# A change to a kernel

A Trainium2 kernel in raw Bass. Each change is traced through the code before it is run; then its result is given, and at the end why.

## The inputs

From the reference program:

~~~python
D_MODEL = 1024
BATCH = 1
SEQ = 256
DEPTH = 1
DEC_BATCH = 1
DEC_SEQ = 1024
PAST_LEN = 128
D_MIX = D_MODEL
POOL_WIDTH = D_MIX // 2
POOL_WINDOWS = (2, 4, 8, 16)
POOL_GROUP = POOL_WIDTH // len(POOL_WINDOWS)
MLSTM_WIDTH = D_MIX - POOL_WIDTH
MLSTM_HEADS = 4
MLSTM_HEAD_DIM = MLSTM_WIDTH // MLSTM_HEADS
CHUNK = 128
N_GATE_COLS = 4 * MLSTM_HEADS
OFF_POOL = 0
OFF_Q = OFF_POOL + POOL_WIDTH
OFF_K = OFF_Q + MLSTM_WIDTH
OFF_V = OFF_K + MLSTM_WIDTH
OFF_O = OFF_V + MLSTM_WIDTH
OFF_G = OFF_O + MLSTM_WIDTH
P_IN = OFF_G + N_GATE_COLS
N_GROUPS = 4
EXPERTS_PER_GROUP = 8
N_EXPERTS = N_GROUPS * EXPERTS_PER_GROUP
TOP_K_INNER = 2
D_EXPERT = D_MODEL // 2
MOE_BLOCK = 128
EPS = 1e-6
kernel_name = "hymba_pool_mlstm_hmoe_encoder"
_drawn_inputs = setup_inputs
def setup_inputs(seed: int = 0) -> dict:
    key = jax.random.key(seed)
    ks = jax.random.split(key, 20)
    f32 = jnp.float32
    nrm = lambda k, shape, s: jax.random.normal(k, shape, f32) * s
    H = MLSTM_HEADS
    i_bias = nrm(ks[6], (DEPTH, 2 * H), 0.1)
    f_bias = jnp.tile(jnp.linspace(3.0, 6.0, H, dtype=f32), 2)[None, :] + nrm(ks[7], (DEPTH, 2 * H), 0.1)
    return {
        "x_prompt": nrm(ks[0], (BATCH, SEQ, D_MODEL), 1.0),
        "x_sample": nrm(ks[1], (DEC_BATCH, DEC_SEQ, D_MODEL), 1.0),
        "norm1_g": 1.0 + nrm(ks[2], (DEPTH, D_MODEL), 0.05),
        "w_in": nrm(ks[3], (DEPTH, D_MODEL, P_IN), D_MODEL ** -0.5),
        "pool_w": nrm(ks[4], (DEPTH, len(POOL_WINDOWS), POOL_GROUP, POOL_GROUP), POOL_GROUP ** -0.5),
        "pool_scale": 1.0 + nrm(ks[5], (DEPTH, POOL_WIDTH), 0.1),
        "gate_b": jnp.concatenate([i_bias, f_bias], axis=-1),
        "head_norm_g": 1.0 + nrm(ks[8], (DEPTH, MLSTM_WIDTH), 0.05),
        "w_out": nrm(ks[9], (DEPTH, D_MIX, D_MODEL), D_MIX ** -0.5),
        "norm2_g": 1.0 + nrm(ks[10], (DEPTH, D_MODEL), 0.05),
        "router_group_w": nrm(ks[11], (DEPTH, D_MODEL, N_GROUPS), D_MODEL ** -0.5),
        "router_group_b": nrm(ks[12], (DEPTH, N_GROUPS), 0.01),
        "router_expert_w": nrm(ks[13], (DEPTH, D_MODEL, N_GROUPS, EXPERTS_PER_GROUP), D_MODEL ** -0.5),
        "router_expert_b": nrm(ks[14], (DEPTH, N_GROUPS, EXPERTS_PER_GROUP), 0.01),
        "expert_w_gate": nrm(ks[15], (DEPTH, N_EXPERTS, D_MODEL, D_EXPERT), D_MODEL ** -0.5),
        "expert_w_up": nrm(ks[16], (DEPTH, N_EXPERTS, D_MODEL, D_EXPERT), D_MODEL ** -0.5),
        "expert_w_down": nrm(ks[17], (DEPTH, N_EXPERTS, D_EXPERT, D_MODEL), D_EXPERT ** -0.5),
        "final_norm_g": 1.0 + nrm(ks[18], (D_MODEL,), 0.05),
    }
def setup_inputs(seed=0):
    import zlib
    import numpy as np
    out = dict(_drawn_inputs(seed))
    spreads = {}
    factors = {'router_group_b': 3.399, 'router_expert_b': 3.554}
    for name, (base, spread) in spreads.items():
        noise = np.random.default_rng([zlib.crc32(name.encode()), seed]).standard_normal(out[name].shape)
        drawn = base * np.exp(spread * noise) if base else spread * noise
        out[name] = __import__('jax').numpy.asarray(drawn.astype(out[name].dtype))
    for name, factor in factors.items():
        out[name] = (out[name] * factor).astype(out[name].dtype)
    return out
~~~

## The kernel

This version passes the check below. Parts that the changes do not touch are left out, as marked.

~~~python
from contextlib import ExitStack
import numpy as np
import concourse.bass as bass
from concourse import mybir
F32 = mybir.dt.float32
F32R = mybir.dt.float32r
BF16 = mybir.dt.bfloat16
I32 = mybir.dt.int32
ALU = mybir.AluOpType
ACT = mybir.ActivationFunctionType
AX = mybir.AxisListType
P = 128
KB = 1024
EPS = 1e-6
MASKED = -1e30
def build(nc, x_prompt, x_sample, norm1_g, w_in, pool_w, pool_scale, gate_b, head_norm_g, w_out,
# ... lines 17 to 21 left out
    NT = T // P
    C0 = S0 // P
    KD = D // P
    NG = pool_w.shape[1]
    WINDOWS = (2, 4, 8, 16)
    H = head_norm_g.shape[1] // P
    PW, MW = NG * P, H * P
# ... lines 29 to 37 left out
    assert (NT, KD, NG, H, KF, E) == (10, 8, 4, 4, 4, 32) and D == 1024
# ... lines 39 to 50 left out
    def at(name, off, shape, dt):
        return nc.alloc_sbuf_tensor_at(name, shape, dt, offset=off)
# ... lines 53 to 65 left out
    edge = const("edge", [P, NG, 16])
    wpool = const("wpool", [P, NG, P])
    pscale = const("pscale", [P, NG])
# ... lines 69 to 87 left out
    ROWS = top[0]
    inter_rows = const("inter_rows", [P, T])
    negm_rows = const("negm_rows", [P, T])
    mixf = at("mixf", ROWS, [P, 2, KD, P], F32)
    rt = at("rt", ROWS + 8 * KB, [P, 512], F32)
    sentinel = at("sentinel", ROWS, [80, E * CAP // 80], I32)
    slot_ramp_i = at("slot_ramp_i", ROWS + 8 * KB, [P, P + 1], I32)
# ... lines 95 to 104 left out
    xT_lo = at("xT_lo", X0 + 40 * KB, [P, KD, T], F32R)
    W0 = X0 + 80 * KB
    w_hi = at("w_hi", W0, [P, 4, KD, P], F32R)
    w_lo = at("w_lo", W0 + 16 * KB, [P, 4, KD, P], F32R)
    w_st = at("w_st", W0 + 32 * KB, [P, 2, KD, P], F32)
    Q0 = W0 + 40 * KB
    qT = at("qT", Q0, [P, H, T], F32)
    kT = at("kT", Q0 + 20 * KB, [P, H, T], F32)
    v = at("v", Q0 + 40 * KB, [P, NT, H, P + 1], F32)
    PADW = 8 + S0 + 8 + S1 + 8
    pos = [8, 16 + S0]
    u_ext = at("u_ext", Q0, [P, NG, PADW], F32)
    ps_a = at("ps_a", Q0 + 4 * NG * PADW, [P, PADW], F32)
    ps_b = at("ps_b", Q0 + 4 * (NG + 1) * PADW, [P, PADW], F32)
    A0 = Q0 + 4 * (NG + 2) * PADW
    x_in = at("x_in", A0, [P, 3, D], F32)
    xn = at("xn", A0 + 12 * KB, [P, 2, D], F32)
    g1_b = at("g1_b", A0 + 20 * KB, [P, D], F32)
    junk = at("junk", A0 + 24 * KB, [P, D], F32)
    g_i, g_f, g_e, g_b, g_m = (at(n, A0 + 5 * KB * i, [64, T], F32)
                               for i, n in enumerate(("g_i", "g_f", "g_e", "g_b", "g_m")))
    V0 = Q0 + 40 * KB + 4 * NT * H * (P + 1)
    ev = at("ev", V0, [P, 4, 512], F32)
    END = V0 + 8 * KB
    assert END <= nc.sbuf_usable_end, (END, nc.sbuf_usable_end, R0)
    h_fb = at("h_fb", X0, [P, 2, NT, MW], F32)
    wo_hi = at("wo_hi", X0 + 40 * KB, [P, KD, D], F32R)
    state = at("state", X0 + 72 * KB, [P, 2, H, P + 1], F32)
    dn = at("dn", X0 + 77 * KB, [P, 2, H], F32)
    rdn = at("rdn", X0 + 77 * KB + 64, [P, 2, H], F32)
    wo_lo = at("wo_lo", W0, [P, KD, D], F32R)
    W_ST = W0 + 32 * KB
    ROWS2 = ROWS + 5 * KB
    WGT_F, QI_F, WGT_B, QI_B, KEY_B = range(5)
    stages = [[(at(f"stage{i}", off, [P, 5, 2, P], F32), 0, 5)] for i, off in enumerate((V0, ROWS, ROWS2, W_ST))]
    stages.append([(at("stage4a", V0 + 5 * KB, [P, 3, 2, P], F32), 0, 3), (at("stage4b", W_ST + 5 * KB, [P, 2, 2, P], F32), 3, 5)])
    def stage_part(st, j):
        tile, first, _ = next(x for x in stages[st] if x[1] <= j < x[2])
        return tile[:, j - first, :, :]
    N_FAR = 4
    first_units = at("first_units", X0 + 40 * KB, [P, KD, T], F32)
    units = [at(f"units{i}", Q0 + 6 * KB * i if i < 3 else V0, [P, H // 2, 6, P], F32) for i in range(4)]
    def unit_part(n, j):
        pair, idx = j % H // 2, 2 * (j // H) + j % 2
        if n < N_FAR:
            t = 2 * n + pair
            return first_units[:, idx, t * P:(t + 1) * P]
        return units[(n - N_FAR) % 4][:, pair, idx, :]
    c_off = [Q0]
    def cbuf(name, shape, dt=F32):
# ... lines 155 to 162 stand in the diff
    x1 = at("x1", END - 4 * NT * D, [P, NT, D], F32)
    g2_b = at("g2_b", X0 + 72 * KB, [P, D], F32)
    og = at("og", X0 + 20 * KB, [P, 2, H, P], F32)
    sq_c = at("sq_c", X0 + 36 * KB, [P, D], F32)
    assert c_off[0] <= END - 4 * NT * D
    m_off = [X0]
    def mbuf(name, shape, dt=F32):
        off = m_off[0]
        m_off[0] += (int(np.prod(shape[1:])) * 4 + 31) // 32 * 32
        return at(name, off, shape, dt)
    NST, NRG = 12, 6
    gx = mbuf("gx", [P, 2, D])
    yo = mbuf("yo", [P, 2, D])
    sg = mbuf("sg", [P, F])
    hh = mbuf("hh", [P, F])
    e_st = mbuf("e_st", [P, NST, 2, 512])
    e_hi = mbuf("e_hi", [P, NRG, 2, 512], F32R)
    e_lo = mbuf("e_lo", [P, NRG, 2, 512], F32R)
    ex_hi = mbuf("ex_hi", [P, 2, KD, P], F32R)
    ex_lo = mbuf("ex_lo", [P, 2, KD, P], F32R)
    ht_hi = mbuf("ht_hi", [P, 2, KF, P], F32R)
    ht_lo = mbuf("ht_lo", [P, 2, KF, P], F32R)
    rows_to = mbuf("rows_to", [P, NT * E + 1], I32)
    row_of = mbuf("row_of", [P, 2], I32)
    row_to = mbuf("row_to", [P, 2], I32)
    assert m_off[0] <= END - 4 * NT * D
    w_rows = at("w_rows", ROWS, [2 * NT, P], F32)
    w_row = at("w_row", ROWS + KB, [P, 2], F32)
    gf_b = at("gf_b", ROWS + 4 * KB, [P, D], F32)
    N_ADDED = 5
    def spare(slot):
        return e_st[:, slot, :, :].rearrange("p a n -> p (a n)")
# ... lines 195 to 201 left out
    psum = nc.alloc_psum_tensor("psum", [P, 8, 512], F32)
    def two(i):
        return psum[:, i:i + 2, :]
    ctx = ExitStack()
    with ctx:
# ... lines 207 to 230 left out
        num_ready, kv_ready, rdn_done, state_done, h_done = (
            sem(n) for n in ("num_ready", "kv_ready", "rdn_done", "state_done", "h_done"))
        wo_load = [sem(f"wo_load{i}") for i in range(2)]
        wohi_done, wolo_done = sem("wohi_done"), sem("wolo_done")
        c_in = [sem(f"c_in{i}") for i in range(2)]
        xc_in = [sem(f"xc_in{i}") for i in range(2)]
        hsum_done, hss_done, hroot_done, hrecip_done, hn_done, hT_ready, mixf_done, mixhi_done, mixlo_done = (
            sem(n) for n in ("hsum_done", "hss_done", "hroot_done", "hrecip_done", "hn_done", "hT_ready", "mixf_done",
                             "mixhi_done", "mixlo_done"))
        out_ready, x1_done, x1root_done, xn2_done, x1T_ready, x1T_done, logits_ready, logits_taken = (
            sem(n) for n in ("out_ready", "x1_done", "x1root_done", "xn2_done", "x1T_ready", "x1T_done", "logits_ready",
# ... lines 242 to 249 left out
        ehi_done, elo_done, piece_used, no_row, gx_zero, ext_ready, exhi_done, exlo_done = (
            sem(n) for n in ("ehi_done", "elo_done", "piece_used", "no_row", "gx_zero",
                             "ext_ready", "exhi_done", "exlo_done"))
# ... lines 253 to 263 left out
        U, G, U_LAST, O, K, Q, VV = 0, NG - 1, NG, NG + 1, NG + 1 + H, NG + 1 + 2 * H, NG + 1 + 3 * H
        NSL = VV + H
        COL = {U: 0, U_LAST: (NG - 1) * P, Q: PW, K: PW + MW, VV: PW + 2 * MW, O: PW + 3 * MW}
# ... lines 267 to 271 left out
        proj += [("u", U + c, NS + half) for half in range(2) for c in range(NG - 1)]
        proj += [("g", G, s) for s in range(NS)]
        proj += [("u", U + c, s) for s in range(1, NS) for c in range(NG - 1)]
# ... lines 275 to 280 left out
        N_FIRST = 2 * (NG - 1)
# ... lines 282 to 300 left out
        for n, (kind, m, s) in enumerate(proj):
            if kind == "o":
                ring.append(("o", m - O, s))
            for g in mixer_after.get(n, ()):
# ... lines 305 to 310 left out
        NU = 2 * NT
# ... lines 312 to 324 left out
        def units_signalled(i, upto=NU):
            return sum(unit_signals(n) for n in range(upto) if unit_sem(n) == i)
        def complete_after(t):
            return 2 * (C0 if t < C0 else max(t, NT - 1 + C0 - t) + 1)
        order = sorted(range(NT), key=complete_after)
        wo_at = dict(zip((4, 5, 7, 9, 11, 13, 15, 16), range(KD)))
# ... lines 331 to 361 left out
        def pe_sum(t):
            return two((0, 2, 6, 4)[ON_PE.index(t) % 4])
# ... lines 364 to 375 left out
        def _(sp):
# ... lines 377 to 466 left out
            def wo_in(i):
                if i >= 2:
                    sp.wait_ge(wolo_done, i - 1)
                sp.dma_start(w_st[:, i % 2, :, :].rearrange("p k n -> p (k n)"),
                             w_out[0, i * P:(i + 1) * P, :]).then_inc(wo_load[i % 2], 16)
            def mixer_in(i):
                t = order[i]
                if i >= 2:
                    sp.wait_ge(mixlo_done, i - 1)
                sp.dma_start(mixf[:, i % 2, 0:NG, :], pooled_dram[:, t * P:(t + 1) * P]
                             .rearrange("(g p) n -> p g n", p=P)).then_inc(c_in[i % 2], 16)
                sp.dma_start(og[:, i % 2, :, :], ogate_dram[:, t * P:(t + 1) * P]
                             .rearrange("(g p) n -> p g n", p=P)).then_inc(c_in[i % 2], 16)
            def x_again(i):
                t = order[i]
                if i >= 2:
                    sp.wait_ge(x1_done, i - 1)
                sp.dma_start(x1[:, t, :], tokens(t, x_prompt, x_sample)).then_inc(xc_in[i % 2], 16)
            for i in range(3):
                block_in(i)
            for i in range(NB):
                if i == N_EARLY - 2:
                    for m in (NSL - 2, NSL - 1):
                        slice_in(m)
                block_out(i)
                if i + 2 < N_EARLY and i >= 1:
                    block_in(i + 2)
                if i == N_EARLY - 1:
                    for j in range(N_EARLY, N_EARLY + 4):
                        block_in(j)
                elif i >= N_EARLY and i + 4 < NB:
                    block_in(i + 4)
                for n in range(N_FAR - 1):
                    if i == blocks_with(2 * n + 2)[0]:
                        if n == 0:
                            for st in range(3):
                                sp.wait_ge(blk_out[st], stage_signals(st, N_EARLY))
                        sp.wait_ge(proj_ready, NPROJ + 2 * n + 2)
                        unit_load(n)
            sp.wait_ge(proj_ready, NPROJ + NT)
            unit_load(N_FAR - 1)
            for st in range(5):
                sp.wait_ge(blk_out[st], stage_signals(st, NB))
            for n in range(N_FAR, NU):
                unit_load(n)
                if N_FAR + 1 <= n < N_FAR + 3:
                    wo_in(n - N_FAR - 1)
# ... lines 514 to 523 stand in the diff
            sp.dma_start(g2_b[:, :], norm2_g[0:1, :].broadcast_to([P, D])).then_inc(norms_in, 16)
            x_again(1)
            for i in range(2, NT):
                mixer_in(i)
                x_again(i)
            def piece_in(piece, src, d2):
                number, slot, _, _ = piece
                wait(sp, elo_done, number - NST + 1)
                dst = e_st[:, slot, :, :]
                sp.dma_start(dst if d2 else dst.rearrange("p a n -> p (a n)"), src).then_inc(e_load[slot], 16)
            def gu_in(i, c):
                w = expert_w_up if c % 2 else expert_w_gate
                kk = 2 * (c // 2)
                piece_in(gu_piece(i, c), w[0, bass.ds(expert_at(i), 1), :, :]
                         .rearrange("a (p k) n -> p (a k) n", k=KD)[:, kk:kk + 2, :], True)
            def down_in(piece, e, c):
                piece_in(piece, expert_w_down[0, bass.ds(expert_at(e), 1), :, :]
                         .rearrange("a (p k) n -> p (a k) n", k=KF)[:, c, :], False)
            sp.wait_ge(hss_done, NT)
            sp.wait_ge(mixf_done, NT)
            for c in range(4):
                gu_in(0, c)
            sp.wait_ge(out_ready, NT)
            sp.wait_ge(x1root_done, NT)
            for i in range(2):
                sp.wait_ge(xn2_out[i], 32 * (NT // 2))
            for c in range(4, 6):
                gu_in(0, c)
            sp.wait_ge(gx_load[0], 16)
            for c in range(6, 8):
                gu_in(0, c)
            for i in range(2):
                sp.wait_ge(list_out[i], 16 * NT)
# ... lines 557 to 596 left out
        def _(pool):
# ... lines 598 to 639 left out
            for i in range(NT):
                pool.tensor_copy(token_parts[:, i, 0:1], slot_ramp_i[:, P:P + 1])
                pool.memset(token_parts[:, i, 1:2], float(order[i])).then_inc(pool_step, 1)
# ... lines 643 to 661 left out
            def entries_out(i):
                pool.wait_ge(slots_done, 2 * i + 2)
                for k in range(2):
                    pool.indirect_dma_start(
                        out=list_dram, out_offset=bass.IndirectOffsetOnAxis(ap=slot_i[:, i, k:k + 1], axis=0),
                        in_=entry[:, order[i], k:k + 1], in_offset=None).then_inc(list_out[i % 2], 16)
            for i, t in enumerate(order):
# ... lines 669 to 712 left out
            def add_rows(t):
                pool.dma_start(x1[:, t, :], y_dram[t * P:(t + 1) * P, :], accum_op=ALU.add).then_inc(rows_added[t], 16)
# ... lines 715 to 766 left out
        def _(pe):
            def product3(out, a, b, start, stop):
                (a_hi, a_lo), (b_hi, b_lo) = a, b
                pe.matmul(out, a_hi, b_hi, start=start, stop=False)
                pe.matmul(out, a_hi, b_lo, start=False, stop=False)
                return pe.matmul(out, a_lo, b_hi, start=False, stop=stop)
# ... lines 773 to 826 left out
            for n, (kind, m, s) in enumerate(proj):
# ... lines 828 to 831 left out
                for k in range(KD):
                    last = product3(psum[:, n % 4, 0:length], (w_hi[:, m % 4, k, :], w_lo[:, m % 4, k, :]),
# ... lines 834 to 837 left out
                for t in transposed_after.get(n, ()):
                    x_transposes(t)
                for g in mixer_after.get(n, ()):
# ... lines 841 to 843 left out
                if kind == "o" and n + 1 < NPROJ and proj[n + 1][0] == "k":
                    pe.wait_ge(ev_full, place["a", NG - 1, 2] + 1)
                    pe.wait_ge(rows_ready, 1)
                    for c in range(NT):
                        for kind, row in enumerate((g_m, g_i, g_b)):
                            o = (c % 3) * 108 + kind * 36
                            last = pe.transpose(psum[:, 4 + c // 3, o:o + 36], row[0:36, c * P:(c + 1) * P],
                                                ident[0:36, 0:36])
                    last.then_inc(turned, 1)
                    for r in range(2 * H):
                        last = pe.matmul(psum[:, 7, 256 + r * NT:256 + (r + 1) * NT], one_row(32 * (r // H) + r % H), mlast[:, :],
                                         start=True, stop=True)
                    last.then_inc(dec_ready, 1)
            for t in range(NT):
                n = NPROJ + t
                for i in blocks_with(t):
                    block_scores(i)
                if t == 0:
                    pe.wait_ge(wlo_done, NSL)
                bank_free(pe, n)
                for k in range(KD):
                    tok = slice(t * P, (t + 1) * P)
                    last = product3(psum[:, n % 4, :], (xT_hi[:, k, tok], xT_lo[:, k, tok]),
                                    (w_hi[:, :, k, :], w_lo[:, :, k, :]), k == 0, k == KD - 1)
                last.then_inc(proj_ready, 1)
            def unit_rows(n):
                step, d, ck = unit(n)
                pe.wait_ge(unit_in[unit_sem(n)], units_signalled(unit_sem(n), n + 1))
                if n >= 2:
                    pe.wait_ge(h_done, n - 1)
                    wait(pe, state_done, states_kept(n - 1))
                for h in range(H):
                    out = psum[:, 4 * (n % 2) + h // 2, (h % 2) * (P + 1):(h % 2 + 1) * (P + 1)]
                    if not from_zero(step):
# ... lines 878 to 883 stand in the diff
                        last = pe.matmul(psum[:, 4 * (n % 2) + 2 + h // 2, (h % 2) * (P + 1):(h % 2 + 1) * (P + 1)],
                                         keys, v[:, ck, h, :], start=True, stop=True)
                if carries(step):
                    last.then_inc(kv_ready, 1)
            def h_transposes(i):
                pe.wait_ge(hn_done, i + 1)
# ... lines 890 to 896 stand in the diff
            pe.wait_ge(v_ones, 1)
# ... lines 898 to 904 stand in the diff
                if half == 0 and first == 0:
                    pe.wait_ge(mixlo_done, t + 1)
                    if t >= 2:
# ... lines 908 to 914 stand in the diff
            def x1_transposes(t):
                pe.wait_ge(x1_done, t + 1)
                if t >= 1:
                    pe.wait_ge(x1T_done, t)
                for k in range(KD):
                    last = pe.transpose(psum[:, 5 + k // 4, (k % 4) * P:(k % 4 + 1) * P], x1[:, order[t], k:D:KD],
                                        ident[:, :])
                last.then_inc(x1T_ready, 1)
            def router(t):
                pe.wait_ge(x1T_done, t + 1)
                if t >= 1:
                    pe.wait_ge(logits_taken, t)
                    pe.wait_ge(slots_done, 2 * t)
                else:
                    pe.wait_ge(rw_done, 1)
                for k in range(KD):
                    last = pe.matmul(psum[:, 7, 0:NL], x1T[:, k, :], rw[:, k, :], start=(k == 0), stop=(k == KD - 1))
                last.then_inc(logits_ready, 1)
            def ranks(t):
                pe.wait_ge(chosen_done, t + 1)
                for t2 in range(t):
# ... lines 936 to 953 stand in the diff
                    ranks(t - 2)
                if t >= 1:
                    x1_transposes(t - 1)
                if 1 <= t and t + 2 < NT:
                    h_transposes(t + 2)
                out_rows(t, 1, 0, 3)
                if t >= 1:
                    router(t - 1)
                out_rows(t, 1, 3, KD)
                if t == 0:
                    h_transposes(2)
            out_rows(NT - 1, 0, 0, 4)
            ranks(NT - 3)
            x1_transposes(NT - 2)
            out_rows(NT - 1, 0, 4, KD)
            router(NT - 2)
            out_rows(NT - 1, 1)
            keep_busy(4)
            x1_transposes(NT - 1)
            ranks(NT - 2)
            keep_busy(3)
            router(NT - 1)
            keep_busy(18)
            ranks(NT - 1)
            pe.wait_ge(slots_done, 2 * NT - 1)
            for t in range(NT):
                last = pe.matmul(psum[:, 7, 200:204], one_hot_rows[:, t, :], token_parts[:, t, :], start=(t == 0),
                                 stop=(t == NT - 1))
            last.then_inc(totals_ready, 1)
            for t in range(NT):
                last = pe.matmul(psum[:, 5, 0:E], onesb[:, :], chosen[:, t, :], start=(t == 0), stop=(t == NT - 1))
            last.then_inc(totals_ready, 1)
# ... lines 986 to 990 left out
            def ex_transposes(i, b):
                pe.wait_ge(gx_load[b], slot_loads(i, b))
                wait(pe, exlo_done, 2 * i)
                for half in range(2):
                    for k in range(4 * half, 4 * half + 4):
                        last = pe.transpose(psum[:, 2 + half, (k % 4) * P:(k % 4 + 1) * P], gx[:, b, k:D:KD], ident[:, :])
                    last.then_inc(ext_ready, 1)
            def gate_up(i, b):
                wait(pe, h_ready, i)
                for c in range(8):
# ... lines 1001 to 1004 left out
                    for kk in range(2):
                        k = 2 * (c // 2) + kk
                        last = product3(psum[:, c % 2, :], (ex_hi[:, b, k, :], ex_lo[:, b, k, :]),
                                        (e_hi[:, r, kk, :], e_lo[:, r, kk, :]), k == 0, k == KD - 1)
                    last.then_inc(piece_used, 1)
            def down(piece, i, b, turned=None):
# ... lines 1011 to 1013 left out
                for c in range(4):
                    number, _, r, _ = piece(c)
                    pe.wait_ge(elo_done, number + 1)
                    for half in range(2):
                        last = product3(psum[:, 4 + half, :], (ht_hi[:, b, c, :], ht_lo[:, b, c, :]),
                                        (e_hi[:, r, half, :], e_lo[:, r, half, :]), c == 0, c == 3)
                    last.then_inc(piece_used, 1)
                    if turned is not None and c == 1:
# ... lines 1022 to 1048 left out
            def first_row_part(j):
# ... lines 1050 to 1054 left out
                for half in range(2):
                    c = slice(512 * half, 512 * half + 512)
                    pe.matmul(pe_sum(t)[:, half, :], ident[:, :], x1[:, t, c], start=True, stop=False)
            def second_row_part(j):
# ... lines 1059 to 1061 left out
                for half in range(2):
                    c = slice(512 * half, 512 * half + 512)
                    last = pe.matmul(pe_sum(t)[:, half, :], ident[:, :], spare(slot)[:, c], start=False, stop=True)
# ... lines 1065 to 1077 left out
        def _(act):
# ... lines 1079 to 1088 left out
            def x_part(t):
                act.wait_ge(xt_ready, t + 1)
                b = 4 + 2 * (t % 2)
                for half in range(2):
                    ins = act.activation(xT_hi[:, 4 * half:4 * half + 4, t * P:(t + 1) * P],
                                         psum[:, b + half, :].rearrange("p (k n) -> p k n", k=4), ACT.Copy)
# ... lines 1095 to 1109 left out
            def take(n):
# ... lines 1111 to 1115 left out
                if kind == "u":
                    g = min(m, NG - 1)
# ... lines 1118 to 1136 left out
                for m2 in parts_after.get(n, ()):
# ... lines 1138 to 1143 left out
                for g in mixer_after.get(n, ()):
# ... lines 1145 to 1190 left out
                if t + 2 < NT:
                    x_root(t + 2)
            for n in range(N_FIRST, NPROJ):
                take(n)
                for i in blocks_after(n):
                    block_weights(i)
            for t in range(NT):
                for i in blocks_with(t):
                    block_weights(i)
                act.wait_ge(proj_ready, NPROJ + t + 1)
                src = psum[:, (NPROJ + t) % 4, :].rearrange("p (h n) -> p h n", h=H)
                if t == 0:
                    act.wait_ge(v_ones, 1)
                act.activation(v[:, t, 0:H - 1, 0:P], src[:, 1:H, :], ACT.Copy)
                act.activation(v[:, t, H - 1, 0:P], src[:, 0, :], ACT.Copy).then_inc(v_took, 1)
            def head_squares(i):
                t = order[i]
                act.wait_ge(hsum_done, i + 1)
                for h in range(H):
                    ins = act.activation(h_fb[:, 1, t, h * P:(h + 1) * P], h_fb[:, 0, t, h * P:(h + 1) * P],
                                         ACT.Square, accum_out=hstat[:, 0, i, h:h + 1])
                ins.then_inc(hss_done, 1)
            def head_roots(first, stop):
                act.wait_ge(hss_done, stop)
                act.activation(hstat[:, 1, first:stop, :], hstat[:, 0, first:stop, :], ACT.Sqrt, bias=epsc[:, :],
                               scale=1.0 / P).then_inc(hroot_done, 1)
            def norm_heads(i):
                act.wait_ge(hrecip_done, max(i, 1))
                t = order[i]
                for h in range(H):
                    ins = act.activation(h_fb[:, 0, t, h * P:(h + 1) * P], h_fb[:, 0, t, h * P:(h + 1) * P], ACT.Copy,
                                         scale=hstat[:, 1, i, h:h + 1])
# ... lines 1223 to 1229 stand in the diff
                act.activation(mix_hi[i % 2][:, :, :], mixf[:, i % 2, :, :], ACT.Copy).then_inc(mixhi_done, 1)
            for n in range(NU):
                step, d, ck = unit(n)
                act.wait_ge(rdn_done, n + 1)
                for h in range(H):
                    ins = act.activation(h_fb[:, d, ck, h * P:(h + 1) * P],
                                         psum[:, 4 * (n % 2) + h // 2, (h % 2) * (P + 1):(h % 2) * (P + 1) + P], ACT.Copy,
                                         scale=rdn[:, n % 2, h:h + 1])
                ins.then_inc(h_done, 1)
                if n == 6:
                    head_squares(0)
                elif n == 8:
                    head_squares(1)
                elif n == 10:
                    head_roots(0, 2)
                elif n in (12, 14):
                    norm_heads((n - 12) // 2)
                i = wo_at.get(n)
                if i is not None:
# ... lines 1249 to 1255 stand in the diff
                if i >= 1:
                    act.wait_ge(x1root_done, i)
                link(act.activation(sq_c[:, :], x1[:, order[i], :], ACT.Square, accum_out=stat[:, 2, i:i + 1]))
                act.activation(stat[:, 3, i:i + 1], stat[:, 2, i:i + 1], ACT.Sqrt, bias=epsc[:, :],
                               scale=1.0 / D).then_inc(x1root_done, 1)
            def x1T_part(i):
                act.wait_ge(x1T_ready, i + 1)
                if i >= 1:
                    act.wait_ge(logits_ready, i)
                for half in range(2):
                    ins = act.activation(x1T[:, 4 * half:4 * half + 4, :],
                                         psum[:, 5 + half, :].rearrange("p (k n) -> p k n", k=4), ACT.Copy)
                ins.then_inc(x1T_done, 1)
            def hi_part(piece):
                number, slot, r, loads = piece
                act.wait_ge(e_load[slot], 16 * loads)
                wait(act, piece_used, number - NRG + 1)
                act.activation(e_hi[:, r, :, :], e_st[:, slot, :, :], ACT.Copy).then_inc(ehi_done, 1)
            head_squares(2)
            head_roots(2, 3)
            head_squares(3)
            head_roots(3, 4)
            norm_heads(2)
            for t in range(NT + 1):
                if t == NT:
                    x1T_part(t - 1)
                if t >= 1:
                    second_root(t - 1)
                if t + 1 < NT:
                    mix_hi_part(t + 1)
                if 1 <= t < NT:
                    x1T_part(t - 1)
# ... lines 1288 to 1299 left out
            def ex_hi_part(i, b):
                for half in range(2):
                    act.wait_ge(ext_ready, 2 * i + 1 + half)
                    act.activation(ex_hi[:, b, 4 * half:4 * half + 4, :],
                                   psum[:, 2 + half, :].rearrange("p (k n) -> p k n", k=4),
# ... lines 1305 to 1368 left out
        def _(dve):
# ... lines 1370 to 1378 left out
            def x_part(t):
                dve.wait_ge(xhi_done, t + 1)
                b = 4 + 2 * (t % 2)
                for half in range(2):
                    k = slice(4 * half, 4 * half + 4)
                    ins = dve.tensor_tensor(xT_lo[:, k, t * P:(t + 1) * P],
                                            psum[:, b + half, :].rearrange("p (k n) -> p k n", k=4),
# ... lines 1386 to 1418 left out
            def pool_group(g):
                w = WINDOWS[g]
                dve.wait_ge(act_took, act_results(last_use[g if g < NG - 1 else U_LAST]))
                wait(dve, pooled, g)
                src, bufs, r = u_ext[:, g, :], (ps_a, ps_b), 1
                link(dve.tensor_tensor(ps_a[:, 1:PADW], src[:, 0:PADW - 1], src[:, 1:PADW], ALU.add))
                lo, hi, cur = 1, PADW, 0
                while 2 * r < w:
                    lo, hi = lo + r, hi - r
                    link(dve.tensor_tensor(bufs[1 - cur][:, lo:hi], bufs[cur][:, lo - r:hi - r],
                                           bufs[cur][:, lo + r:hi + r], ALU.add))
# ... lines 1430 to 1458 left out
            def gates_in(s, n):
# ... lines 1460 to 1463 left out
                dve.tensor_scalar(g_i[:, a:a + length], psum[0:64, n % 4, 0:length], gbias[:, 0:1], None, ALU.add)
                dve.tensor_scalar(g_f[:, a:a + length], psum[64:P, n % 4, 0:length], gbias[:, 1:2], None,
                                  ALU.add).then_inc(gates_took, 1)
            def gate_rows():
# ... lines 1468 to 1473 left out
                for c in range(NT):
                    ins = dve.tensor_tensor_scan(g_f[:, c * P:(c + 1) * P], g_b[:, c * P:(c + 1) * P],
                                                 zero_row[:, :], 0.0, ALU.add, ALU.add)
                link(ins)
            def gate_rows_stabilised():
# ... lines 1479 to 1484 left out
                for a, b in ((0, S0), (S0, T)):
                    ins = dve.tensor_tensor_scan(g_m[:, a:b], g_b[:, a:b], g_e[:, a:b], 0.0, ALU.add, ALU.max)
                link(ins)
                m_end = ends(g_m)
                for a, b in ((0, C0), (C0, NT)):
                    dve.tensor_tensor(mprev[:, a + 1:b], m_end[:, a:b - 1], b_end[:, a:b - 1], ALU.add)
# ... lines 1491 to 1520 left out
            for n, (kind, m, s) in enumerate(proj):
# ... lines 1522 to 1525 left out
                for m2 in parts_after.get(n, ()):
# ... lines 1527 to 1537 left out
                if n + 1 == last_use[NG - 2]:
                    gate_rows_stabilised()
                if n + 1 == last_use[U_LAST]:
                    dve.wait_ge(edges_done, N_EDGE)
                    for g in range(NG):
# ... lines 1543 to 1548 left out
            def heads_out(n):
                step, d, ck = unit(n)
                b = 4 * (n % 2)
                num = psum[:, b:b + 2, 0:2 * (P + 1)].rearrange("p b (h n) -> p b h n", h=2)
                low = cols[:, ck, 1, d * H:(d + 1) * H].rearrange("p (b h) -> p b h", b=2)
                den = dn[:, n % 2, :].rearrange("p (b h) -> p b h", b=2)
                dve.wait_ge(num_ready, n + 1)
                wait(dve, h_done, n - 1)
                link(dve.tensor_tensor(den, num[:, :, :, P], low, ALU.max))
                link(dve.scalar_tensor_tensor(out=den, in0=num[:, :, :, P], scalar=-1.0, in1=den, op0=ALU.mult,
                                              op1=ALU.max))
                dve.reciprocal(rdn[:, n % 2, :], dn[:, n % 2, :]).then_inc(rdn_done, 1)
                if not carries(step):
                    return
                dve.wait_ge(kv_ready, states_kept(n + 1))
                gained = psum[:, b + 2:b + 4, 0:2 * (P + 1)].rearrange("p b (h n) -> p b h n", h=2)
                if from_zero(step):
                    ins = dve.tensor_copy(state[:, d, :, :].rearrange("p (b h) n -> p b h n", b=2), gained)
                else:
                    for h in range(H):
                        old = state[:, d, h, :]
                        ins = dve.scalar_tensor_tensor(out=old, in0=old,
                                                       scalar=decay[:, d * H + h, step:step + 1],
                                                       in1=gained[:, h // 2, h % 2, :], op0=ALU.mult, op1=ALU.add)
                ins.then_inc(state_done, 1)
            def head_sum(i):
                t = order[i]
                dve.wait_ge(h_done, complete_after(t))
                dve.tensor_tensor(h_fb[:, 0, t, :], h_fb[:, 0, t, :], h_fb[:, 1, t, :], ALU.add).then_inc(hsum_done, 1)
            def head_reciprocal(part, first, stop):
                dve.wait_ge(hroot_done, part)
                dve.reciprocal(hstat[:, 1, first:stop, :], hstat[:, 1, first:stop, :]).then_inc(hrecip_done, 1)
            def mix(i):
                b = i % 2
# ... lines 1583 to 1589 stand in the diff
            def mix_lo_part(i):
                b = i % 2
                dve.wait_ge(mixhi_done, i + 1)
                dve.tensor_tensor(mix_lo[b][:, :, :], mixf[:, b, :, :], mix_hi[b][:, :, :].bitcast(F32),
                                  ALU.subtract).then_inc(mixlo_done, 1)
# ... lines 1595 to 1610 stand in the diff
                    head_reciprocal(1, 0, 2)
            for i in range(summed, NT):
                head_sum(i)
            def residual(i):
                b, t = i % 2, order[i]
# ... lines 1616 to 1622 stand in the diff
                link(dve.reciprocal(stat[:, 3, i:i + 1], stat[:, 3, i:i + 1]))
                if i >= 2:
                    dve.wait_ge(xn2_out[b], 32 * (i // 2))
                if i == 0:
                    dve.wait_ge(norms_in, 32)
                dve.scalar_tensor_tensor(out=xn2[:, b, :], in0=x1[:, t, :], scalar=stat[:, 3, i:i + 1],
                                         in1=g2_b[:, :], op0=ALU.mult, op1=ALU.mult).then_inc(xn2_done, 1)
            lg, el = rt[:, 16:16 + GR], rt[:, 16 + GR:16 + NL]
            gtop, gr, etop, er, etop2, er2 = (rt[:, 52 + i:53 + i] for i in range(6))
            eq, oh_g, oh_e = rt[:, 60:68], rt[:, 68:72], rt[:, 72:88]
            esel, esel2 = rt[:, 88:96], rt[:, 96:104]
            emask, both, prod, rank = rt[:, 128:160], rt[:, 160:224], rt[:, 224:288], rt[:, 288:320]
            slot_f = rt[:, 320:322]
            def first_max(values, n, top, key, one_hot):
                link(dve.tensor_reduce(top, values, AX.X, ALU.max))
                link(dve.scalar_tensor_tensor(out=eq[:, 0:n], in0=values, scalar=top, in1=ramp[:, EPG - n:EPG],
                                              op0=ALU.is_ge, op1=ALU.mult))
                link(dve.tensor_reduce(key, eq[:, 0:n], AX.X, ALU.max))
                link(dve.tensor_scalar(one_hot, ramp[:, EPG - n:EPG], key, None, ALU.is_equal))
            def route(t):
                dve.wait_ge(logits_ready, t + 1)
                wait(dve, chosen_done, t)
                dve.scalar_tensor_tensor(out=rt[:, 16:16 + NL], in0=psum[:, 7, 0:NL], scalar=stat[:, 3, t:t + 1],
                                         in1=rbias[:, :], op0=ALU.mult, op1=ALU.add).then_inc(logits_taken, 1)
                dve.wait_ge(logits_taken, t + 1)
                first_max(lg, GR, gtop, gr, oh_g)
                dve.tensor_scalar(rgs[:, order[t], :], lg, gtop, None, ALU.subtract)
                by_group = emask.rearrange("p (g e) -> p g e", g=GR)
                link(dve.tensor_tensor(by_group, el.rearrange("p (g e) -> p g e", g=GR),
                                       oh_g.unsqueeze(2).broadcast_to([P, GR, EPG]), ALU.mult))
                link(dve.tensor_reduce(esel, emask.rearrange("p (g e) -> p e g", g=GR), AX.X, ALU.add))
                first_max(esel, EPG, etop, er, oh_e[:, 0:EPG])
                link(dve.scalar_tensor_tensor(out=esel2, in0=oh_e[:, 0:EPG], scalar=MASKED, in1=esel,
                                              op0=ALU.mult, op1=ALU.add))
                first_max(esel2, EPG, etop2, er2, oh_e[:, EPG:2 * EPG])
                swap = swapped[:, order[t]:order[t] + 1]
                link(dve.tensor_tensor(swap, er2, er, ALU.is_gt))
                dve.scalar_tensor_tensor(out=entry[:, order[t], :], in0=turn_sizes[:, :], scalar=swap,
                                         in1=rowval[:, :, order[t]], op0=ALU.mult, op1=ALU.add)
                dve.tensor_tensor(rd21[:, order[t]:order[t] + 1], etop2, etop, ALU.subtract)
# ... lines 1663 to 1668 left out
                dve.tensor_tensor(chosen[:, t, :], both[:, 0:E], both[:, E:2 * E], ALU.add).then_inc(chosen_done, 1)
            def list_rows(t):
                dve.wait_ge(rank_ready, t + 1)
                wait(dve, slots_done, 2 * t)
                link(dve.scalar_tensor_tensor(out=rank, in0=psum[:, 7, 64:64 + E], scalar=float(E), in1=ebase[:, :],
                                              op0=ALU.mult, op1=ALU.add))
# ... lines 1675 to 1680 left out
                link(dve.tensor_reduce(slot_f, prod.rearrange("p (k e) -> p k e", k=2), AX.X, ALU.add))
# ... lines 1682 to 1690 left out
            for t in range(NT + 1):
                if t >= 1:
                    residual(t - 1)
                if t + 1 < NT:
                    mix(t + 1)
# ... lines 1696 to 1699 left out
                if t + 1 < NT:
                    mix_lo_part(t + 1)
# ... lines 1702 to 1708 left out
            link(dve.tensor_reduce(rt[:, 328:329], rt[:, 324:328], AX.X, ALU.add))
            dve.tensor_scalar(first_row[:, :], rt[:, 328:329], 2.0 * T, None, ALU.add).then_inc(totals_read, 1)
            dve.wait_ge(totals_ready, 2)
            link(dve.tensor_reduce(rt[0:1, 330:331], psum[0:1, 5, 0:E], AX.X, ALU.max))
            link(dve.tensor_scalar(half_steps[0:1, 1:2], rt[0:1, 330:331], -1.0, None, ALU.add))
# ... lines 1714 to 1716 left out
            def ex_lo_part(i, b):
                for half in range(2):
                    k = slice(4 * half, 4 * half + 4)
                    dve.wait_ge(exhi_done, 2 * i + 1 + half)
                    dve.tensor_tensor(ex_lo[:, b, k, :], psum[:, 2 + half, :].rearrange("p (k n) -> p k n", k=4),
# ... lines 1722 to 1751 left out
            dve.tensor_scalar(wts[:, 1, :], rd21[:, :], 1.0, None, ALU.add)
            link(dve.tensor_reduce(wts[:, 0, :], rgs[:, :, :], AX.X, ALU.add))
# ... lines 1754 to 1758 left out
            link(dve.tensor_tensor(wts[:, 0, :], wts[:, 0, :], wts[:, 2, :], ALU.add))
# ... lines 1760 to 1791 left out
            def early_sum(t):
                slot = early_slot(t)
                dve.wait_ge(e_load[slot], 16 * (last_i + 2))
                dve.tensor_tensor(x1[:, t, :], x1[:, t, :], spare(slot), ALU.add).then_inc(f_sum, 1)
            def late_sum(t):
# ... lines 1797 to 1800 left out
                dve.tensor_tensor(x1[:, t, :], x1[:, t, :], spare(slot), ALU.add).then_inc(f_sum, 1)
# ... lines 1802 to 1836 left out
~~~

## The check

Each version is built for the chip and then run in the instruction-level simulator with its race detector on. The run must end, and the outputs must be finite and agree with the reference within bounds. A version can fail by a data race, a semaphore race, a deadlock, NaN or inf, wrong values, a read of memory that it has not written, or a refusal by the build. The simulator fills memory that was never written with NaN and refuses most reads of bytes that still belong to an earlier tile. The race detector takes semaphore waits and drains, with what follows from them, as order. Queue order serves between TensorE's matmuls and transposes, except in the row-tile case below; on another engine it does not order a compute instruction's write after an earlier compute instruction's read, whatever the distance. It also counts as data races, when nothing orders them, two engines on one PSUM bank and 32-partition quadrant, reads included; two matmuls from different row tiles of one tiling mode into one bank and quadrant; and two Pool instructions in which different Q7 cores both read or both write the same 16 partitions, the cores being counted from each operand's start partition. A wait on an engine's compute instruction covers its earlier compute instructions. Most reads of SBUF or PSUM bytes last written under another tensor's name are refused, padding included.

## Change 1, to the kernel above

~~~diff
--- before.py
+++ after.py
@@ -155,8 +155,8 @@
         off = c_off[0]
         c_off[0] += (int(np.prod(shape[1:])) * 4 + 31) // 32 * 32
         return at(name, off, shape, dt)
-    mix_hi = [at("mix_hi0", W_ST, [P, KD, P], F32R), cbuf("mix_hi1", [P, KD, P], F32R)]
-    mix_lo = [at("mix_lo0", W_ST + 4 * KB, [P, KD, P], F32R), cbuf("mix_lo1", [P, KD, P], F32R)]
+    mix_hi = [cbuf("mix_hi0", [P, KD, P], F32R), at("mix_hi1", W_ST, [P, KD, P], F32R)]
+    mix_lo = [cbuf("mix_lo0", [P, KD, P], F32R), at("mix_lo1", W_ST + 4 * KB, [P, KD, P], F32R)]
     xn2 = cbuf("xn2", [P, 2, D])
     x1T = cbuf("x1T", [P, KD, P])
     one_hot_rows = cbuf("one_hot_rows", [P, NT, P], BF16)
@@ -514,10 +514,11 @@
                 i = wo_at.get(n - 5)
                 if i is not None and 2 + i < KD:
                     wo_in(2 + i)
+                if n == NU - 5:
+                    sp.wait_ge(hss_done, 2)
+                    mixer_in(0)
                 if n == NU - 1:
-                    sp.wait_ge(hss_done, 2)
-                    for i in range(2):
-                        mixer_in(i)
+                    mixer_in(1)
             sp.wait_ge(h_done, NU)
             sp.wait_ge(state_done, states_kept(NU))
             x_again(0)
@@ -878,6 +879,8 @@
                         pe.matmul(out, unit_part(n, H + h), state[:, d, h, :], start=True, stop=False)
                     last = pe.matmul(out, unit_part(n, h), v[:, ck, h, :], start=from_zero(step), stop=True)
                 last.then_inc(num_ready, 1)
+                if n == NU - 3:
+                    pe.wait_ge(mixf_done, 1)
                 for h in range(H):
                     keys = unit_part(n, 2 * H + h) if d else kT[:, h, ck * P:(ck + 1) * P]
                     if carries(step):
@@ -890,7 +893,7 @@
                 if i >= 1:
                     pe.wait_ge(mixf_done, i)
                 for k in range(H):
-                    last = pe.transpose(psum[:, 4 if i else 2, k * P:(k + 1) * P],
+                    last = pe.transpose(psum[:, 4 if i else 6, k * P:(k + 1) * P],
                                         h_fb[:, 0, order[i], k * P:(k + 1) * P], ident[:, :])
                 last.then_inc(hT_ready, 1)
             pe.wait_ge(v_took, NT)
@@ -898,7 +901,7 @@
             pe.wait_ge(s_done, NB)
             for n in range(NU):
                 unit_rows(n)
-                if n == NU - 3:
+                if n == NU - 4:
                     pe.wait_ge(state_done, states_kept(n))
                     h_transposes(0)
             def out_rows(t, half, first=0, stop=KD):
@@ -908,7 +911,7 @@
                         pe.wait_ge(x1_done, t - 1)
                 for k in range(first, stop):
                     c = slice(half * 512, (half + 1) * 512)
-                    last = product3(psum[:, 2 * (t % 2) + half, :], (mix_hi[t % 2][:, k, :], mix_lo[t % 2][:, k, :]),
+                    last = product3(psum[:, 2 - 2 * (t % 2) + half, :], (mix_hi[t % 2][:, k, :], mix_lo[t % 2][:, k, :]),
                                     (wo_hi[:, k, c], wo_lo[:, k, c]), k == 0, k == KD - 1)
                 if half == 1 and stop == KD:
                     last.then_inc(out_ready, 1)
@@ -936,18 +939,18 @@
                     pe.matmul(psum[:, 7, 64:64 + E], onesb[:, :], chosen[:, t2, :], start=(t2 == 0), stop=False)
                 pe.matmul(psum[:, 7, 64:64 + E], laterb[:, :], chosen[:, t, :], start=(t == 0),
                           stop=True).then_inc(rank_ready, 1)
-            pe.wait_ge(wolo_done, KD)
-            pe.wait_ge(h_done, NU - 1)
+            pe.wait_ge(wolo_done, KD - 1)
             pe.wait_ge(consts_done, N_CONST)
             def keep_busy(count):
                 for n in range(count):
                     pe.matmul(psum[:, 4, :], mix_hi[1][:, n % KD, :], mix_hi[1][:, 0:4, :], start=True, stop=True)
             for t in range(NT - 1):
                 if t == 0:
-                    out_rows(t, 0, 0, 4)
+                    out_rows(t, 0, 0, KD - 1)
+                    pe.wait_ge(wolo_done, KD)
+                    out_rows(t, 0, KD - 1, KD)
                     pe.wait_ge(h_done, NU)
                     h_transposes(1)
-                    out_rows(t, 0, 4, KD)
                 else:
                     out_rows(t, 0)
                 if t >= 2:
@@ -1223,7 +1226,7 @@
                 ins.then_inc(hn_done, 1)
             def mix_hi_part(i):
                 act.wait_ge(mixf_done, i + 1)
-                if i == 0:
+                if i == 1:
                     act.wait_ge(wolo_done, KD)
                 if i >= 2:
                     act.wait_ge(out_ready, i - 1)
@@ -1249,7 +1252,7 @@
                     act.wait_ge(wo_load[i % 2], 16 * (i // 2 + 1))
                     act.activation(wo_hi[:, i, :], w_st[:, i % 2, :, :].rearrange("p k n -> p (k n)"),
                                    ACT.Copy).then_inc(wohi_done, 1)
-                if n == NU - 3:
+                if n == NU - 4:
                     mix_hi_part(0)
             def second_root(i):
                 act.wait_ge(x1_done, i + 1)
@@ -1583,7 +1586,7 @@
                 dve.wait_ge(c_in[b], 32 * (i // 2 + 1))
                 dve.wait_ge(hT_ready, i + 1)
                 for k in range(H):
-                    ins = dve.scalar_tensor_tensor(out=mixf[:, b, NG + k, :], in0=psum[:, 4 if i else 2, k * P:(k + 1) * P],
+                    ins = dve.scalar_tensor_tensor(out=mixf[:, b, NG + k, :], in0=psum[:, 4 if i else 6, k * P:(k + 1) * P],
                                                    scalar=hgain[:, k:k + 1], in1=og[:, b, k, :],
                                                    op0=ALU.mult, op1=ALU.mult)
                 ins.then_inc(mixf_done, 1)
@@ -1595,16 +1598,16 @@
             summed = 0
             for n in range(NU):
                 heads_out(n)
+                if n == NU - 4:
+                    mix(0)
                 if n == NU - 3:
-                    mix(0)
-                i = wo_at.get(n - 1)
-                if i is not None:
+                    mix_lo_part(0)
+                i = wo_at.get(n - 2 if n >= NU - 3 else n - 1)
+                if i is not None and n != NU - 3:
                     dve.wait_ge(wohi_done, i + 1)
                     dve.tensor_tensor(wo_lo[:, i, :], w_st[:, i % 2, :, :].rearrange("p k n -> p (k n)"),
                                       wo_hi[:, i, :].bitcast(F32), ALU.subtract).then_inc(wolo_done, 1)
-                if n == NU - 2:
-                    mix_lo_part(0)
-                while n < NU - 3 and summed < NT and complete_after(order[summed]) + 2 <= n:
+                while n < NU - 4 and summed < NT and complete_after(order[summed]) + 2 <= n:
                     head_sum(summed)
                     summed += 1
                 if n == 11:
@@ -1616,7 +1619,7 @@
                 dve.wait_ge(out_ready, i + 1)
                 dve.wait_ge(xc_in[b], 16 * (i // 2 + 1))
                 x1_t = x1[:, t, :].rearrange("p (a n) -> p a n", a=2)
-                dve.tensor_tensor(x1_t, x1_t, two(2 * b), ALU.add).then_inc(x1_done, 1)
+                dve.tensor_tensor(x1_t, x1_t, two(2 - 2 * b), ALU.add).then_inc(x1_done, 1)
             def second_norm(i):
                 b, t = i % 2, order[i]
                 dve.wait_ge(x1root_done, i + 1)
~~~

### Trace

1. The diff, hunk by hunk.
- `mix_hi`/`mix_lo`: parity 0 moves to `cbuf` (from Q0), parity 1 to W_ST and W_ST+4 KB.
- SP: `mixer_in(0)` issues at n=15 after `hss_done` 2; `mixer_in(1)` stays at n=19.
- PE `unit_rows`: at n=17, a wait on `mixf_done` 1 before the key products.
- `h_transposes(0)`: bank 6 instead of 2, after unit 16 instead of 17.
- `out_rows`: banks 2,3 for even t and 0,1 for odd.
- PE: `wolo_done` KD-1, then KD before k=7; the `h_done` NU-1 wait goes.
- ACT: the `wolo_done` KD wait moves to i=1; `mix_hi_part(0)` runs at n=16.
- DVE: `mix` reads bank 6 for i=0; `mix(0)` at 16, `mix_lo_part(0)` at 17, wo_lo and head_sum trips shift; `residual` reads `two(2 - 2 * b)`.

2. Does `mix_hi0` land on a live unit? `units[0]` spans Q0..Q0+6 KB and holds units 4, 8, 12, 16. `mix_hi0` takes Q0..Q0+4 KB. ACT writes it after `mixf_done` 1, which follows `mix(0)`'s `dve.wait_ge(hT_ready, i + 1)`. That increment sits on a transpose PE issues after all of `unit_rows(16)`, and TensorE matmuls complete in program order. Unit 16 is fully read, and no unit 20 reloads it. Closed.

3. `mix_lo0` takes Q0+4..Q0+8 KB, reaching 2 KB into `units[1]`, which holds unit 17. A pair is 6×512 B = 3 KB, so the overlap is pair 0, idx 0..3, which is j=0,1,4,5: operands of the numerator products. The key parts, idx 4,5, start at Q0+8 KB. DVE writes after `heads_out(17)`, whose `dve.wait_ge(num_ready, n + 1)` needs 18, set by the last numerator matmul. The key reads touch other bytes. The overlap is exactly safe.

4. The parity 1 pair lies on `w_st`: slot 0 under `mix_hi1`, slot 1 under `mix_lo1`. `mix_hi_part(1)` waits `wolo_done` KD, so both slots' last reads are over. `mix_lo_part(1)` waits `mixhi_done` 2, which carries that order back to DVE. Closed.

5. Can `mixer_in(0)` at n=15 hit live bytes? `og[:, 0]` at X0+20 KB is `h_fb[:, 1, 0]`, and `og[:, 1]` is chunk 1. With C0=2, `complete_after` gives 4, 4, then 14, 14, ..., so order starts 0, 1, 5, 6. `hss_done` 2 means both chunks have been summed and squared, the squares into those same bytes. `mixf` at ROWS lies on stages, whose `blk_out` counts SP awaited before unit 4. `mixer_in(1)` follows on SP behind the same wait. The DRAM stores of pooled and gate rows are ordered by unprinted lines.

6. PSUM bank 6. Unit 15 put its gained state in banks 6,7; PE waits `state_done` `states_kept(16)` before transposing, so DVE's read is over. Unit 17 writes keys into bank 6 only after the new `mixf_done` 1, set by `mix(0)`'s last read. Its numerators use 4,5, whose earlier readers are covered by `h_done` 16. No conflict.

7. Do the waits form a cycle around units 16 to 18? PE in unit 17 issues num_ready 18, then waits on DVE `mix(0)`. DVE reaches it after `heads_out(16)`; it needs `c_in[0]` 32 (SP n=15) and `hT_ready` 1 (already issued by PE). ACT at n=16 gives `h_done` 17, then needs `wo_load` for i=7, issued by SP at n=18 behind `wolo_done` 6, DVE's n=14 trip. None of those waits needs ACT's later work. `mix_hi_part(0)` then needs `mixf_done` 1. DVE at n=17 waits `mixhi_done` 1. The chain advances.

8. Wo_lo trips: n=5,6,8,10,12,14 do i=0..5; n=16 does 6; n=17 looks up 15 again but is skipped; n=18 looks up 16, i=7; n=19 finds none. `wolo_done` reaches 8 with each i once. SP `wo_in(6)` at n=16 needs 5, and `wo_in(7)` needs 6. Consistent.

9. `n < NU - 4` leaves chunks 5 and 6, due at n=16, to `range(summed, NT)`. ACT asks for `hsum_done` 3 only in `head_squares(2)`, after its unit loop. Nothing stalls.

10. `out_rows(0)` in banks 2,3 without `h_done` 19: unit 18 numerators use 0,1. The last keys there are unit 16's (a final step carries none, by `carries`), read before DVE's `mix_lo_part(0)`; PE waits `mixlo_done` 1. `wolo_done` 7 covers k=0..6, and the wait for 8 precedes k=7. `h_transposes(1)` into bank 4 and later t=1 into banks 0,1 follow `h_done` 20. `residual` reads two(2) for b=0 and two(0) for b=1, matching. The accumulation groups remain whole, one per bank.

11. `keep_busy` reads `mix_hi[1]`, now at W_ST. W_ST is X0+112 KB. Adding mbuf: gx to yo 16 KB, sg and hh 4, e_st 48, e_hi 24, so `e_lo` starts at X0+92 KB and its slot 5 is 112..116 KB, the same bytes. Before, these reads hit ex_hi slot 1. Could DVE write e_lo slot 5 during `keep_busy(18)`? Piece 5 loads only after `out_ready` NT and all xn2 stores, so out_rows(9) is safe. `list_rows(9)` waits `rank_ready` 10, from `ranks(NT - 1)` after `keep_busy(18)`; anything DVE does after that, or after its `totals_ready` wait, is ordered after `keep_busy(18)`. The DVE lines writing e_lo are left out; a conversion of piece 5 before `list_rows(9)` would race with `keep_busy(18)`. Nothing printed places it there.

12. Likewise `mix_lo1` lies on ex_hi slot 0, whose writer waits for `ext_ready`, after PE's out rows. `mix_hi0`/`mix_lo0` lie on ex_hi slot 1 and ex_lo slot 0, also filled only after those transposes.

13. Weighing: all printed hazards close. The riskiest visible access is `mix_lo0` over unit 17, closed by `num_ready` 18; the remaining doubt is `keep_busy` over e_lo slot 5, resting on unprinted lines. The forecast is that the version passes, with a data race as the alternative.

Verdict before the run: it passes the check (chance of passing: 69 in 100).

### Result

The version failed with a data race.

~~~text
RaceCondition: Single-core race (core 0)
WRITE(e_lo_147) without proper synchronization with prior op READ(mix_hi1_131) which is PE instruction #2787, but this WRITE is only synchronized with PE instructions through #2786.
Prior Instruction I-4618 :  PE Matmult out=[dt.float32@psum_set+2048:[[4096, 128], [1, 512]]] in=[dt.float32r@mix_hi1_131_set:[[1024, 128], [1, 512]], dt.float32r@mix_hi1_131_set:[[1024, 128], [1, 128]]] start_tensor_calc=True stop_tensor_calc=True tile_size=(128, 128) tile_position=(0, 0) 
Current Instruction I-8189 : DVE TensorTensor wait:S[ehi_done]>=6 out=[dt.float32r@e_lo_147_set+5120:[[6144, 128], [1, 1024]]] in=[dt.float32@e_st_145_set+5120:[[12288, 128], [1, 1024]], dt.float32@e_hi_146_set+5120:[[6144, 128], [1, 1024]]] op=AluOpType.subtract  update:S[elo_done]++1
~~~

## Trying a fix

Step 11 named this pair. The DVE write at `e_lo_147_set+5120` is slot 5, issued on `ehi_done` 6; PE #2787 reads `mix_hi1`, likely in `keep_busy(4)`, one past the `out_ready` matmul. `keep_busy` has to read bytes free until `ex_transposes`, and `mix_hi[0]` now holds them at Q0.

~~~diff
--- before.py
+++ after.py
@@ -944,5 +944,5 @@
             def keep_busy(count):
                 for n in range(count):
-                    pe.matmul(psum[:, 4, :], mix_hi[1][:, n % KD, :], mix_hi[1][:, 0:4, :], start=True, stop=True)
+                    pe.matmul(psum[:, 4, :], mix_hi[0][:, n % KD, :], mix_hi[0][:, 0:4, :], start=True, stop=True)
             for t in range(NT - 1):
                 if t == 0:
~~~

`mix_hi[0]` sits at Q0, where `keep_busy` read before the change. Its last write is item 8, which PE awaited through `mixlo_done` 9. The later tile there is `ex_hi` slot 1, written only after `ext_ready` counts that PE issues behind the filler matmuls. `out_rows(9)`, the last use of the W_ST pair, precedes `out_ready` 10. A fault after the reported instruction, in lines left out, could still show, but the old bytes make that unlikely. Chance of passing: 91 in 100.

The patched version passed the check.

The run confirms `mix_hi[0]` as a cure, though no chip ran the patched version. No order is added and nothing of the change is given up. "likely in `keep_busy(4)`, one past the `out_ready` matmul" is false: piece 5 waits for `x1root_done` 10, which follows `x1T_ready` 10, issued after `keep_busy(4)`. `keep_busy(5)`, in lines left out behind `ex_transposes(0, 0)`, fits. No other printed place needs mending.

## Why change 1 failed

The change put `mix_hi[1]` at W_ST, so `keep_busy` read the bytes of `e_lo` slot 5, and DVE's write there was not ordered after that read. The place of that write stands in lines left out; the message shows that the order is missing. A wait covers the PE instruction that increments and those before it, not filler issued after it. Before the change the filler read X0+120 KB, `ex_hi` slot 1, whose writer waits for `ext_ready` from transposes behind the filler.

On a chip the results would likely be unharmed (not run): the filler only reads, and its bank 4 output is overwritten by `down`'s first product with start set.

The trace in hindsight. Step 11 computed the overlap and named the pair, then set it aside with "Nothing printed places it there." That weighs the write against `keep_busy(18)` alone, not against filler issued later, such as `keep_busy(5)`.

The printed code gave no order after later filler. `for c in range(4, 6): gu_in(0, c)` releases piece 5 after `out_ready` NT, `x1root_done` NT and the `xn2` stores. `hi_part` for piece 5 adds only `e_load` and a `piece_used` wait on number-NRG+1, which is 0. `x1root_done` NT follows `keep_busy(4)`, through `x1T_part(9)`, but nothing printed puts any of these waits after the filler issued later. Six pieces also fill the six `NRG` slots exactly, which suggests early conversion.

Step 13 then ranked this as residual doubt and forecast a pass.

To carry over. When a buffer swap moves a filler matmul's operand onto bytes reused by a later phase, find a wait that puts the new writer after the last filler read, or let the filler read other bytes for which such order exists; a wait on the last useful matmul does not cover filler issued after it.
